# A change to a kernel

A Trainium2 kernel in raw Bass. Each change is traced through the code before it is run; then its result is given, and at the end why.

## The inputs

From the reference program:

~~~python
D_MODEL = 1024
BATCH = 1
SEQ = 1024
DEPTH = 1
CHUNK = 64
Q_BLOCK = 128
PLE_DIM = 256
DEEPNORM_ALPHA = (2 * DEPTH) ** 0.25
DEEPNORM_BETA = (8 * DEPTH) ** -0.25
LN_EPS = 1e-5
RMS_EPS = 1e-6
MIX_WIDTH = D_MODEL
HEAD_DIM = 64
POOL_WIDTH = MIX_WIDTH // 4
POOL_GROUPS = 4
POOL_GROUP_DIM = POOL_WIDTH // POOL_GROUPS
POOL_WINDOWS = (2, 4, 8, 16)
SSD_WIDTH = 3 * MIX_WIDTH // 8
SSD_HEADS = SSD_WIDTH // HEAD_DIM
SSD_GROUPS = 2
SSD_STATE = 128
SSD_CONV = 4
SSD_XBC_WIDTH = SSD_WIDTH + 2 * SSD_GROUPS * SSD_STATE
SB_WIDTH = MIX_WIDTH - POOL_WIDTH - SSD_WIDTH
SB_HEADS = SB_WIDTH // HEAD_DIM
COL_POOL = 0
COL_Z = COL_POOL + POOL_WIDTH
COL_XBC = COL_Z + SSD_WIDTH
COL_DT = COL_XBC + SSD_XBC_WIDTH
COL_Q = COL_DT + SSD_HEADS
COL_K = COL_Q + SB_WIDTH
COL_V = COL_K + SB_WIDTH
IN_COLS = COL_V + SB_WIDTH
D_FF = ((8 * D_MODEL // 3 + 255) // 256) * 256
FFN_CONV = 3
kernel_name = 'hybrid_pool_ssd_stickbreak_deepnorm_trunk'
_drawn_inputs = setup_inputs
def setup_inputs(seed: int = 0) -> dict:
    key = jax.random.key(seed)
    ks = jax.random.split(key, 26)
    def nrm(k, shape, scale):
        return jax.random.normal(k, shape, jnp.float32) * scale
    dt0 = jnp.exp(jax.random.uniform(ks[6], (DEPTH, SSD_HEADS), jnp.float32, np.log(1e-3), np.log(1e-1)))
    return {
        'x': nrm(ks[0], (BATCH, SEQ, D_MODEL), 1.0),
        'p': nrm(ks[1], (DEPTH, BATCH, SEQ, PLE_DIM), 1.0),
        'w_in': nrm(ks[2], (DEPTH, D_MODEL, IN_COLS), D_MODEL ** -0.5),
        'pool_w': nrm(ks[3], (DEPTH, POOL_GROUPS, POOL_GROUP_DIM, POOL_GROUP_DIM), POOL_GROUP_DIM ** -0.5),
        'pool_scale': 1.0 + nrm(ks[4], (DEPTH, POOL_WIDTH), 0.1),
        'ssd_conv_w': nrm(ks[5], (DEPTH, SSD_CONV, SSD_XBC_WIDTH), SSD_CONV ** -0.5),
        'ssd_conv_b': nrm(ks[7], (DEPTH, SSD_XBC_WIDTH), 0.01),
        'ssd_dt_bias': dt0 + jnp.log(-jnp.expm1(-dt0)),
        'ssd_a_log': jnp.log(jax.random.uniform(ks[8], (DEPTH, SSD_HEADS), jnp.float32, 1.0, 16.0)),
        'ssd_d': 1.0 + nrm(ks[9], (DEPTH, SSD_HEADS), 0.1),
        'ssd_norm_w': 1.0 + nrm(ks[10], (DEPTH, SSD_WIDTH), 0.05),
        'w_out': nrm(ks[11], (DEPTH, MIX_WIDTH, D_MODEL), MIX_WIDTH ** -0.5 * DEEPNORM_BETA),
        'ln1_g': 1.0 + nrm(ks[12], (DEPTH, D_MODEL), 0.05),
        'ln1_b': nrm(ks[13], (DEPTH, D_MODEL), 0.01),
        'ffn_w_up': nrm(ks[14], (DEPTH, D_MODEL, 2 * D_FF), D_MODEL ** -0.5),
        'ffn_conv_w': nrm(ks[15], (DEPTH, FFN_CONV, 2 * D_FF), FFN_CONV ** -0.5),
        'ffn_conv_b': nrm(ks[16], (DEPTH, 2 * D_FF), 0.01),
        'ffn_w_down': nrm(ks[17], (DEPTH, D_FF, D_MODEL), D_FF ** -0.5 * DEEPNORM_BETA),
        'ln2_g': 1.0 + nrm(ks[18], (DEPTH, D_MODEL), 0.05),
        'ln2_b': nrm(ks[19], (DEPTH, D_MODEL), 0.01),
        'ple_w_gate': nrm(ks[20], (DEPTH, D_MODEL, D_MODEL), D_MODEL ** -0.5),
        'ple_w_proj': nrm(ks[21], (DEPTH, PLE_DIM, D_MODEL), PLE_DIM ** -0.5 * DEEPNORM_BETA),
    }
def setup_inputs(seed=0):
    import zlib
    import numpy as np
    out = dict(_drawn_inputs(seed))
    spreads = {}
    factors = {'pool_scale': 2.836,
     'ssd_conv_b': 8.0,
     'ssd_d': 2.94,
     'ssd_norm_w': 3.986,
     'ln1_b': 5.434,
     'ffn_conv_b': 8.0,
     'ln2_b': 5.693}
    for name, (base, spread) in spreads.items():
        noise = np.random.default_rng([zlib.crc32(name.encode()), seed]).standard_normal(out[name].shape)
        drawn = base * np.exp(spread * noise) if base else spread * noise
        out[name] = __import__('jax').numpy.asarray(drawn.astype(out[name].dtype))
    for name, factor in factors.items():
        out[name] = (out[name] * factor).astype(out[name].dtype)
    return out
~~~

## The kernel

This version passes the check below. Parts that the changes do not touch are left out, as marked.

~~~python
from contextlib import ExitStack
import numpy as np
import concourse.bass as bass
from concourse import mybir
F32 = mybir.dt.float32
F32R = mybir.dt.float32r
I32 = mybir.dt.int32
SIGN = -2 ** 31
ALU = mybir.AluOpType
ACT = mybir.ActivationFunctionType
P = 128
D = 1024
S = 1024
HALF = 512
KT = D // P
MT = S // P
HEAD = 64
POOL_W = 256
SSD_W = 384
SSD_HEADS = 6
STATE = 128
CONV = 4
FF = 2816
FF_TILES = FF // P
PER_CHUNK = 2
CHUNKS = FF_TILES // PER_CHUNK
FF_CONV = 3
PLE_TILES = 2
ALPHA = 2.0 ** 0.25
LN_EPS = 1e-5
RMS_EPS = 1e-6
SCALE = HEAD ** -0.5
PAIRS = 3
BIG = 3.0e38
NEG = -3.0e4
COL_Z = POOL_W
COL_XBC = COL_Z + SSD_W
COL_DT = COL_XBC + SSD_W + 4 * STATE
COL_Q = COL_DT + SSD_HEADS
COL_K = COL_Q + 384
COL_V = COL_K + 384
H_TILES = ["x0", "x1", "x2", "B0", "B1", "C0", "C1", "z0", "z1", "z2", "p0", "p1"]
WINDOWS = [["v1", "q1", "k1", "x0", "x1", "x2"], ["v2", "q2", "k2", "B0", "B1", "C0"],
           ["dt", "C1", "z0", "z1", "z2", "p0", "p1"]]
IN_TILES = ["v0", "q0", "k0"] + [t for w in WINDOWS for t in w]
IN_COLS = {"q": COL_Q, "k": COL_K, "v": COL_V, "x": COL_XBC, "B": COL_XBC + SSD_W,
           "C": COL_XBC + SSD_W + 2 * STATE, "z": COL_Z, "p": 0}
TURNED = ["v0", "v1", "v2", "dt"]
UNITS = [("in", 0), ("in", 1)] + [("x", i) for i in range(KT)] + [("in", i) for i in range(2, len(IN_TILES))]
OUT_ORDER = [5, 6, 7, 0, 1, 3, 2, 4]
# ... lines 51 to 57 left out
UNIT = {u: n for n, u in enumerate(UNITS)}
RAWS = 2
RINGS = 3
RING_OF = {}
# ... lines 62 to 65 left out
TABLES = ["ident", "ones", "tri_le", "mask_lt", "cap_lt", "cap_le", "neg_ge", "neg_lt",
          "pool_cnt", "rms_0", "rms_1", "rms_2", "from_first", "from_last"]
STEPS = [(g, qh, kb, hd) for g in range(PAIRS) for qh in range(2)
         for kb in range(4 * qh + 3, -1, -1) for hd in range(2)]
NSTEP = len(STEPS)
PER_PAIR = NSTEP // PAIRS
def first_col(n):
    _, qh, kb, _ = STEPS[n]
    return max(0, P * kb - HALF * qh)
def on_diagonal(n):
    _, qh, kb, _ = STEPS[n]
    return kb >= 4 * qh
def ple_item(kind, j):
    return (2 * j if j > 1 else j) + (0 if kind == "gate" else 1 if j > 1 else 2)
def raw_place(n):
    return n if n < UNIT[("x", 0)] else n - KT
# ... lines 82 to 110 left out
PROLOGUE, BY_STEP = projection_plan()
PLACE = {}
for _it in PROLOGUE + [x[0] for s in BY_STEP for x in s]:
    PLACE[(_it[1], _it[2]) if _it[0] != "turn" else ("turn%d" % _it[1], _it[2])] = _it[3]
DONE_AT = [[it for it, part, parts in s if part == parts - 1] for s in BY_STEP]
STARTS = {}
# ... lines 117 to 120 left out
SPLIT_AT = {}
for _r in range(5, len(IN_TILES)):
    SPLIT_AT.setdefault(STARTS[_r - 2] + 1, []).append(_r)
CONV_AT = [26, 31, 36, 50, 54, 58, 63]
DT_AT = 57
SUMS_AT = 2 + next(s for s, d in enumerate(DONE_AT) if any(it[0] == "sums" for it in d))
BY_RING = {r: n for n, r in RING_OF.items()}
QK_ORDER = [(it[1], it[2]) for it in PROLOGUE + [i for d in DONE_AT for i in d]
            if it[0] == "tile" and it[1][0] in "qk"]
TASKS = ["xt0", "xt1", "bt0", "bt1", "xt2", "xt3", "st0", "st1", "st2", "st3", "cb0", "cb1", "cu0", "cu1",
         "cu2", "cu3", "yy0", "cu4", "cu5", "yy1", "po0", "po1", "yy2", "rm0", "sp0", "sp2"]
TAIL = TASKS.index("rm0")
def task_place(name):
    pairs = [t % 4 if t < TAIL else 2 + (t - TAIL) % 2 for t in range(len(TASKS))]
    t = TASKS.index(name)
    return pairs[t], pairs[:t].count(pairs[t])
DTN = MT * SSD_HEADS
PARAM_SIZES = {"conv_w": 28, "conv_b": 7, "pool_scale": 2, "pool_inv": 2, "ssd_d": 3, "norm_w": 3, "dt_bias": DTN,
               "a_log": DTN, "ln1_g": KT, "ln1_b": KT, "ff_w": 3 * 2 * FF_TILES, "ff_b": 2 * FF_TILES}
PARAMS, N_PARAMS = {}, 0
for _k, _n in PARAM_SIZES.items():
    PARAMS[_k] = N_PARAMS
    N_PARAMS += _n
def build(nc, ctx, a, out):
    kb = 1024
    top = [2 * kb]
    def put(name, shape, dt=F32, at=None):
        size = -(-4 * int(np.prod(shape[1:])) // 32) * 32
        if at is None:
            at = top[0]
            top[0] += size
        assert at + size <= 229368, (name, at, size)
        return nc.alloc_sbuf_tensor_at(name, shape, dt, offset=at)
    def sem(name):
        return ctx.enter_context(nc.semaphore(name))
# ... lines 156 to 161 left out
    pool_w = put("pool_w", [P, 2, P])
    par = put("params", [P, N_PARAMS])
    sm = put("small", [P, 10, DTN])
    st = put("ln_stats", [P, MT, 16])
    x0 = top[0]
    xh = put("x_hi", [P, KT, S], F32R)
    xl = put("x_lo", [P, KT, S], F32R)
    mh = put("mix_hi", [P, KT, S], F32R, x0)
    ml = put("mix_lo", [P, KT, S], F32R, x0 + 32 * kb)
    xdt = put("x_dt", [P, MT, SSD_W], F32, x0 + 2 * 4 * kb)
    xw = put("x_weighted", [P, MT, SSD_W], F32, x0 + (32 + 2 * 4) * kb)
    pa = put("pool_a", [P, S], F32, x0 + 32 * kb)
    pb = put("pool_b", [P, S], F32, x0 + 36 * kb)
    slot0 = top[0]
    def over(name, shape, first, dt=F32, of=0):
        assert first + (4 * int(np.prod(shape[1:])) + of * kb) / (4 * kb) <= 28, name
        return put(name, shape, dt, slot0 + (4 * first + of) * kb)
    stage = over("x_stage", [P, KT, S], 0)
    ht = over("h_tiles", [P, len(H_TILES), S], 1)
    sets = [13, 7]
    qh = [over("q_hi%d" % i, [P, S], sets[i], F32R) for i in range(2)]
# ... lines 183 to 192 left out
    sp = over("softplus", [P, HALF], 18, F32, 26)
    sb = over("sb_out", [P, PAIRS, S], 25)
    cv = over("conv", [P, 7, S], 0)
    bn = over("b_natural", [P, 2, MT, P], 13)
# ... lines 197 to 219 left out
    on = over("o_norm", [P, 4, D], 11)
    h2h = over("last_h_hi", [P, PER_CHUNK, S], 15, F32R)
    h2l = over("last_h_lo", [P, PER_CHUNK, S], 17, F32R)
    ps = ctx.enter_context(nc.psum_tensor("ps", [P, 8, HALF], F32))
    def two(i):
        return ps[:, 2 * i:2 * i + 2, :].rearrange("p b n -> p (b n)")
    def table(name):
        return tab[:, TABLES.index(name), :]
    def param(name, i=0, n=1):
        c = PARAMS[name] + i
        return par[:, c:c + n]
    const_in = sem("const_in")
    const_r = sem("const_r")
    x_raw = [sem("x_raw%d" % i) for i in range(KT)]
    raw_in = [sem("raw_in%d" % i) for i in range(RAWS)]
    hi_done = sem("hi_done")
    split_done = sem("split_done")
    barrier = sem("barrier")
    p_full = sem("p_full")
    p_free = [sem("p_free%d" % i) for i in range(2)]
    qk_hi = sem("qk_hi")
    z_full, zs_done, na_done = sem("z_full"), sem("zs_done"), sem("na_done")
    e_done, l_done, lo_done = sem("e_done"), sem("l_done"), sem("lo_done")
    tri_full, u_done, w_done, av_done = sem("tri_full"), sem("u_done"), sem("w_done"), sem("av_done")
    o_out = sem("o_out")
    dve_chain = sem("dve_chain")
    pool_chain = sem("pool_chain")
    dt_v = sem("dt_v")
    dt_a = sem("dt_a")
    tap_done, conv_done, silu_done = sem("tap_done"), sem("conv_done"), sem("silu_done")
    d_full = sem("d_full")
    d_free = [sem("d_free%d" % i) for i in range(4)]
    decay_done = sem("decay_done")
    arg_done, wexp_done, wt_done = sem("arg_done"), sem("wexp_done"), sem("wt_done")
    xdt_done = sem("xdt_done")
    xw_done = sem("xw_done")
    hg_done, sq_done, nrm_done = sem("hg_done"), sem("sq_done"), sem("nrm_done")
    var_done, sqrt_done = sem("var_done"), sem("sqrt_done")
    rms_done = sem("rms_done")
    mixh = sem("mix_hi_done")
    ssd_split = sem("ssd_split")
    sb_split = sem("sb_split")
    pooled = sem("pooled")
    x_in, y_full, y_read, v_eps, v_sqrt = sem("x_in"), sem("y_full"), sem("y_read"), sem("v_eps"), sem("v_sqrt")
    y_norm, t_full, x1_done, x1_split = sem("y_norm"), sem("t_full"), sem("x1_done"), sem("x1_split")
    u_full, u_free, sig_done = sem("u_full"), sem("u_free"), sem("sig_done")
    tap_ff, tap_mid, silu_ff, prod_mid, h_done = (
        sem("tap_ff"), sem("tap_mid"), sem("silu_ff"), sem("prod_mid"), sem("h_done"))
    dn_full, dn_added = sem("dn_full"), sem("dn_added")
    ln_in, o_full, o_eps, o_sqrt, o_aff, o_nrm, o_gain, o_bias = (
        sem("ln_in"), sem("o_full"), sem("o_eps"), sem("o_sqrt"), sem("o_aff"), sem("o_nrm"), sem("o_gain"),
        sem("o_bias"))
    stored = [sem("stored%d" % i) for i in range(4)]
    def meet(eng, k):
        eng.drain().then_inc(barrier, 1)
        eng.wait_ge(barrier, 4 * k)
    def wait_evacuated(eng, p):
        eng.wait_ge(p_free[p % 2], p // 2 + 1)
    def bank_of(p):
        return ps[:, p if p < 4 else p % 2, :]
    def unit_place(n, lo):
        kind, i = UNITS[n]
        if kind == "x":
            return (xl if lo else xh)[:, i, :]
        if kind == "out":
            return (ol if lo else oh)[i][:, :]
        if kind == "p":
            return (pl if lo else ph)[:, i, :]
        if kind == "proj":
            return (pwl if lo else pwh)[:, i, :]
        return (wl if lo else wh)[:, RING_OF[n] % RINGS, :]
    def wait_ring_free(eng, n, it=0):
        if n not in RING_OF or RING_OF[n] < RINGS:
            return
        kind, i = UNITS[BY_RING[RING_OF[n] - RINGS]]
        if kind == "in":
            eng.wait_ge(p_full, PLACE[(IN_TILES[i], 1)] + 1)
        elif kind == "gate":
            eng.wait_ge(u_full, ple_item("gate", i) + 1)
        elif kind == "up":
            eng.wait_ge(u_full, 2 * KT + i + 1 + 4 * it)
        else:
            eng.wait_ge(dn_full, 16 * (i // 2 + 1) + 16 * it)
    def unit_raw(n):
        return stage[:, UNITS[n][1], :] if UNITS[n][0] == "x" else raw[:, n % RAWS, :]
    def hi(n, it=0):
        if UNITS[n][0] == "x":
            nc.scalar.wait_ge(x_raw[UNITS[n][1]], 16)
        else:
            nc.scalar.wait_ge(raw_in[n % RAWS], 16 * (raw_place(n) // RAWS + 1) + 16 * 6 // RAWS * it)
        wait_ring_free(nc.scalar, n, it)
        nc.scalar.activation(unit_place(n, False), unit_raw(n), ACT.Copy).then_inc(hi_done, 1)
    def lo(n, it=0, eng=nc.vector):
        eng.wait_ge(hi_done, n + 1 + 6 * it)
        eng.tensor_tensor(unit_place(n, True), unit_raw(n), unit_place(n, False).bitcast(F32),
                                ALU.subtract).then_inc(split_done, 1)
    def per_head(row, c):
        return sm[:, row, c * SSD_HEADS:(c + 1) * SSD_HEADS].unsqueeze(2).broadcast_to([P, SSD_HEADS, HEAD])
    def heads(ap):
        return ap.rearrange("p (h d) -> p h d", h=SSD_HEADS)
    block = ctx.enter_context(nc.Block())
    @block.sync
    def _(eng):
        def unit_source(n):
            kind, i = UNITS[n]
            return a["u_" + kind][i]
        def load(n):
            if raw_place(n) >= RAWS:
                eng.wait_ge(split_done, n - RAWS + 1 if raw_place(n) >= 2 * RAWS else n - KT - RAWS + 1)
            eng.dma_start(raw[:, n % RAWS, :], unit_source(n)).then_inc(raw_in[n % RAWS], 16)
        def load_x(i):
            eng.dma_start(stage[:, i, :], unit_source(UNIT[("x", i)])).then_inc(x_raw[i], 16)
# ... lines 332 to 336 left out
        eng.dma_start(tab[:, :, :].rearrange("p t n -> p (t n)"), a["tables"]).then_inc(const_in, 16)
        eng.dma_start(par[:, :], a["params"]).then_inc(const_in, 16)
        eng.dma_start(pool_w[:, :, :].rearrange("p t n -> p (t n)"), a["pool_w"]).then_inc(const_in, 16)
        for n in range(UNIT[("in", 2)], UNIT[("out", OUT_ORDER[-1])] + 1):
# ... lines 341 to 370 left out
    def _(eng):
        mm = nc.tensor.matmul
        def three(dst, w_hi, w_lo, x_hi, x_lo, first, last):
            mm(dst, w_hi, x_hi, start=first, stop=False)
            mm(dst, w_hi, x_lo, start=False, stop=False)
            return mm(dst, w_lo, x_hi, start=False, stop=last)
# ... lines 377 to 419 left out
        def suffix(n):
            hd, c0 = STEPS[n][3], first_col(n)
            first = STEPS[n][2] == 4 * STEPS[n][1] + 3
            eng.wait_ge(lo_done, n + 1)
            dst = ps[:, 4 + hd, c0:]
            mm(dst, neg_ge[:, :], sph[:, n % 3, c0:], start=first, stop=False, skip_group_check=True)
            mm(dst, neg_ge[:, :], spl[:, n % 3, c0:], start=False, stop=True,
               skip_group_check=True).then_inc(tri_full, 1)
# ... lines 428 to 456 left out
        for it in PROLOGUE[4:]:
# ... lines 458 to 471 left out
        def bank_pair(name):
            pair, before = task_place(name)
            if before and name[:2] == "sp":
                eng.wait_ge(var_done, 1)
            elif before:
                eng.wait_ge(d_free[pair], before)
            return two(pair)
        def turn(dst, src):
            return nc.tensor.transpose(dst, src, table("ident"))
        def evacuated(name):
            pair, before = task_place(name)
            eng.wait_ge(d_free[pair], before + 1)
# ... lines 484 to 500 left out
        for name in TASKS:
# ... lines 502 to 516 left out
            elif kind == "po":
                eng.wait_ge(pooled, 2)
            elif kind == "rm":
                eng.wait_ge(sq_done, 2)
# ... lines 521 to 583 left out
        def back(m):
            eng.wait_ge(y_norm, m + 1)
            if m >= 2:
                eng.wait_ge(x1_done, m - 1)
            dst = two(2 + m % 2)
            for kt in range(KT):
                last = turn(dst[:, kt * P:(kt + 1) * P], yn[:, m % 2, kt * P:(kt + 1) * P])
            last.then_inc(t_full, 1)
# ... lines 592 to 596 left out
        def column_tile(item, slot, n, it=0, halves=(0, 1)):
            eng.wait_ge(split_done, n + 1 + 6 * it)
            for h in halves:
                s_ = slice(h * HALF, (h + 1) * HALF)
                for kt in range(KT):
                    c = slice(kt * P, (kt + 1) * P)
                    last = three(two(item % 2)[:, s_], wh[:, slot, c], wl[:, slot, c], mh[:, kt, s_], ml[:, kt, s_],
                                 kt == 0, kt == KT - 1)
            if 1 in halves:
                last.then_inc(u_full, 1)
        def gate_item(j, halves=(0, 1)):
            n = UNIT[("gate", j)]
            column_tile(ple_item("gate", j), RING_OF[n] % RINGS, n, 0, halves)
        def proj_item(j):
            dst = two(ple_item("proj", j) % 2)
            c = slice(j * P, (j + 1) * P)
            for h in range(2):
                s_ = slice(h * HALF, (h + 1) * HALF)
                for i in range(PLE_TILES):
                    last = three(dst[:, s_], pwh[:, i, c], pwl[:, i, c], ph[:, i, s_], pl[:, i, s_],
                                 i == 0, i == PLE_TILES - 1)
            last.then_inc(u_full, 1)
# ... lines 619 to 638 left out
        def up(t, n, it=0):
            if t == 0:
                eng.wait_ge(sig_done, KT)
            else:
                eng.wait_ge(u_free, 2 * KT + t - 1 + 4 * it)
            column_tile(2 * KT + t, RING_OF[n] % RINGS, n, it)
        def turn_back(m):
            if m in (0, MT // 2):
                eng.wait_ge(dn_added, 16 * (CHUNKS - 1) + 8 + 8 * (m // 4))
            if m == 0:
                eng.wait_ge(u_free, 2 * KT + 4 * CHUNKS)
            elif m >= 2:
                eng.wait_ge(o_nrm, m - 1)
            for kt in range(KT):
                last = turn(two(m % 2)[:, kt * P:(kt + 1) * P], acc[:, kt, m * P:(m + 1) * P])
            last.then_inc(o_full, 1)
        def down(n, d, it=0, by_half=False):
            hi_, lo_ = (h2h, h2l) if by_half else (hh, hl)
            def part(k, i, first, last):
                j, h = (k % 8, k // 8) if by_half else (k // 2, k % 2)
                s_, c = slice(h * HALF, (h + 1) * HALF), slice(j * P, (j + 1) * P)
                slot = (RING_OF[n] + i) % RINGS
                return three(ps[:, 4 + k % 4, :], wh[:, slot, c], wl[:, slot, c], hi_[:, i, s_], lo_[:, i, s_],
                             first, last)
# ... lines 663 to 681 left out
        def chunk(c, n, it=0):
            up(4 * c, n, it)
            down(n + 1, 16 * (c - 1), it)
            for t in (1, 2, 3):
                up(4 * c + t, n + 2 + t, it)
# ... lines 687 to 697 left out
    def _(eng):
        act = nc.scalar.activation
        def evacuate(it):
# ... lines 701 to 706 left out
            if kind == "turn":
                act(vn[name % 2][:, 4 * h:4 * h + 4, :].rearrange("p m n -> p (m n)"), bank,
                    ACT.Copy).then_inc(p_free[p % 2], 1)
            elif name in H_TILES:
                if name == "p1":
                    for hh_ in range(2):
                        wait_evacuated(eng, PLACE[("turn3", hh_)])
                act(ht[:, H_TILES.index(name), s_], bank, ACT.Copy).then_inc(p_free[p % 2], 1)
            elif name in TURNED:
                g = TURNED.index(name)
                if g:
                    for hh_ in range(2):
                        wait_evacuated(eng, PLACE[("turn%d" % (g - 1), hh_)])
                act(vt[:, s_], bank, ACT.Copy).then_inc(p_free[p % 2], 1)
            else:
                g = int(name[1])
                act((qh if name[0] == "q" else kh)[g % 2][:, s_], bank, ACT.Copy).then_inc(qk_hi, 1)
        for n in range(UNIT[("in", 2)]):
            hi(n)
        eng.wait_ge(const_in, 48)
        act(neg_ge[:, :], table("neg_ge"), ACT.Copy)
        act(neg_lt[:, :], table("neg_lt"), ACT.Copy).then_inc(const_r, 1)
        nc.scalar.preload_act_table_set("natural_log_exp_and_others")
        hi(UNIT[("in", 2)])
        for it in PROLOGUE[:4]:
# ... lines 732 to 734 left out
        for it in PROLOGUE[4:]:
            evacuate(it)
        for n in range(-2, NSTEP + 1):
# ... lines 738 to 747 left out
            if 0 <= n + 2 < NSTEP:
                k, c0 = n + 2, first_col(n + 2)
                eng.wait_ge(z_full, k + 1)
                if k >= 3:
                    eng.wait_ge(u_done, k - 2)
                act(zs[:, k % 3, c0:], ps[:, 2 + k % 2, c0:], ACT.Copy, scale=SCALE).then_inc(zs_done, 1)
            for it in (DONE_AT[n - 1] if 1 <= n <= NSTEP else []):
                evacuate(it)
            for r in SPLIT_AT.get(n, []):
                hi(UNIT[("in", r)])
            if n in CONV_AT:
# ... lines 759 to 761 left out
                if j:
                    eng.wait_ge(conv_done, j)
                act(cv[:, j, :], ht[:, j, :], ACT.Identity, scale=param("conv_w", 4 * j + 3),
                    bias=param("conv_b", j)).then_inc(tap_done, 1)
            if n == DT_AT + 1:
                eng.wait_ge(dt_v, 1)
                act(sm[:, 2, :], sm[:, 1, :], ACT.Exp).then_inc(dt_a, 1)
                eng.wait_ge(dt_a, 1)
                act(sm[:, 2, :], sm[:, 2, :], ACT.Ln, bias=1.0)
                act(sm[:, 4, :], param("a_log", 0, DTN), ACT.Exp).then_inc(dt_a, 1)
            if n == SUMS_AT:
                eng.wait_ge(decay_done, 1)
                act(sm[:, 8, :], sm[:, 8, :], ACT.Exp).then_inc(dt_a, 1)
                act(sm[:, 9, :], sm[:, 7, :], ACT.Exp).then_inc(dt_a, 1)
            if n >= 1 and STEPS[n - 1][2] == 0 and STEPS[n - 1][3] == 1:
                g, q_half = STEPS[n - 1][:2]
                eng.wait_ge(av_done, n)
                act(sb[:, g, q_half * HALF:(q_half + 1) * HALF], ps[:, 6 + q_half, :],
                    ACT.Copy).then_inc(o_out, 1)
            if n == NSTEP - 1:
                eng.wait_ge(conv_done, 7)
                for j in range(3):
                    act(cv[:, j, :], cv[:, j, :], ACT.Silu).then_inc(silu_done, 1)
        meet(eng, 1)
        def task(name):
            eng.wait_ge(d_full, TASKS.index(name) + 1)
            pair = task_place(name)[0]
            return two(pair), d_free[pair]
        for j in (3, 4):
            act(cv[:, j, :], cv[:, j, :], ACT.Silu).then_inc(silu_done, 1)
        for g in range(2):
            src, free = task("bt%d" % g)
            act(bn[:, g, :, :].rearrange("p m n -> p (m n)"), src, ACT.Copy).then_inc(free, 1)
        for j in (5, 6):
            act(cv[:, j, :], cv[:, j, :], ACT.Silu).then_inc(silu_done, 1)
        for j in range(3):
            act(ht[:, 7 + j, :], ht[:, 7 + j, :], ACT.Silu).then_inc(silu_done, 1)
        for g in range(2):
            src, free = task("cb%d" % g)
            act(cb[:, g, :], src, ACT.Copy).then_inc(free, 1)
        def exponents(h):
            eng.wait_ge(arg_done, h + 1)
            if h >= 4:
                eng.wait_ge(d_full, TASKS.index("yy0") + 1)
            elif h >= 2:
                eng.wait_ge(sb_split, 3)
                eng.wait_ge(d_full, TASKS.index("st3") + 1)
            act(wt[h // 2 % 2][:, h % 2, :], tmp[:, :], ACT.Exp).then_inc(wexp_done, 1)
            src, free = task("cu%d" % h)
            act(ce[h // 2 % 2][:, h % 2, :], src, ACT.Exp).then_inc(free, 1)
        def squared(i):
            eng.wait_ge(hg_done, i + 1)
            act(cv[:, 3 + i, :], cv[:, i, :], ACT.Square).then_inc(sq_done, 1)
        nc.scalar.preload_act_table_set("natural_log_exp_and_others")
        for h in range(SSD_HEADS):
            exponents(h)
        squared(0)
        eng.wait_ge(d_full, TASKS.index("yy1") + 1)
        hi(UNIT[("out", 5)])
        hi(UNIT[("out", 6)])
        for k in range(2):
            src, free = task("po%d" % k)
            act(mh[:, k, :], src, ACT.Copy, scale=param("pool_scale", k)).then_inc(mixh, 1)
        squared(1)
        hi(UNIT[("out", 7)])
        squared(2)
        nc.scalar.preload_act_table(ACT.Sqrt)
        for k in (0, 1):
            hi(UNIT[("out", k)])
        eng.wait_ge(var_done, 1)
        act(tmp[:, :], tmp[:, :], ACT.Sqrt).then_inc(sqrt_done, 1)
        for k, unit in enumerate(OUT_ORDER[5:]):
            hi(UNIT[("out", unit)])
            i = (1, 0, 2)[k]
            eng.wait_ge(nrm_done, k + 1)
            act(mh[:, 2 + i, :], cv[:, i, :], ACT.Copy).then_inc(mixh, 1)
        def gain_bias(m):
            eng.wait_ge(t_full, m + 1)
            for kt in range(KT):
                last = act(acc[:, kt, m * P:(m + 1) * P], two(2 + m % 2)[:, kt * P:(kt + 1) * P], ACT.Identity,
                           scale=param("ln1_g", kt), bias=param("ln1_b", kt))
            last.then_inc(x1_done, 1)
        hi(UNIT[("gate", 0)])
        hi(UNIT[("gate", 1)])
        for m in range(MT):
            eng.wait_ge(v_eps, m + 1)
            act(st[:, m, 15:16], st[:, m, 14:15], ACT.Sqrt).then_inc(v_sqrt, 1)
            if m >= 2:
                gain_bias(m - 2)
        gain_bias(MT - 2)
# ... lines 852 to 864 left out
        def tap(c, t, it=0):
            item = 2 * KT + 4 * c + t
            eng.wait_ge(u_full, item + 1 + 4 * it)
            if c or t >= 2:
                eng.wait_ge(h_done, 2 * c + t // 2 + 2 * it)
            w, b = PARAMS["ff_w"] + 3 * (4 * c + t) + 2, PARAMS["ff_b"] + 4 * c + t
            act(cf[:, t % 2, :], two(item % 2), ACT.Identity, scale=column(w, 12, it),
                bias=column(b, 4, it)).then_inc(tap_ff, 1)
        def column(c, step, it):
            return par[:, c:c + 1] if isinstance(it, int) else par[:, bass.ds(c + step * it, 1)]
        def gate(c, i, it=0):
            eng.wait_ge(u_free, 2 * KT + 4 * c + 2 * i + 1 + 4 * it)
            act(cf[:, 0, :], cf[:, 0, :], ACT.Silu).then_inc(silu_ff, 1)
# ... lines 878 to 887 left out
        def chunk(c, n, it=0):
# ... lines 889 to 925 left out
    def _(eng):
        v = nc.vector
        chained = [0]
        def link(ins):
            chained[0] += 1
            ins.then_inc(dve_chain, 1)
            eng.wait_ge(dve_chain, chained[0])
        def evacuate(it):
            kind, name, h, p = it
            if kind == "sums":
# ... lines 936 to 938 left out
                wait_evacuated(eng, p)
                v.tensor_tensor(sm[:, 8, :], sm[:, 7, :], sm[:, 6, :], ALU.subtract).then_inc(decay_done, 1)
            elif kind == "turn" and name == 3:
                eng.wait_ge(p_full, p + 1)
                f = slice(4 * h * SSD_HEADS, 4 * (h + 1) * SSD_HEADS)
                by_tile = lambda ap: ap.rearrange("p (m n) -> p m n", m=4)
                v.tensor_tensor(by_tile(sm[:, 0, f]), by_tile(ps[:, p % 2, :])[:, :, 0:SSD_HEADS],
                                by_tile(param("dt_bias", 4 * h * SSD_HEADS, 4 * SSD_HEADS)),
                                ALU.add).then_inc(p_free[p % 2], 1)
            elif kind == "tile" and name[0] in "qk":
                g, s_ = int(name[1]), slice(h * HALF, (h + 1) * HALF)
                eng.wait_ge(qk_hi, QK_ORDER.index((name, h)) + 1)
                hi_, lo_ = (qh, ql) if name[0] == "q" else (kh, kl)
                v.tensor_tensor(lo_[g % 2][:, s_], bank_of(p), hi_[g % 2][:, s_].bitcast(F32),
                                ALU.subtract).then_inc(p_free[p % 2], 1)
        for n in range(UNIT[("in", 2)] + 1):
            lo(n)
        eng.wait_ge(const_in, 48)
        for it in PROLOGUE[:4]:
# ... lines 958 to 960 left out
        for it in PROLOGUE[4:]:
            evacuate(it)
        for n in range(-2, NSTEP + 1):
            if 0 <= n < NSTEP:
                c0, hd = first_col(n), STEPS[n][3]
                eng.wait_ge(tri_full, n + 1)
                if n >= 2:
                    eng.wait_ge(av_done, n - 1)
                ins = v.tensor_tensor(u[:, n % 2, c0:], zs[:, n % 3, c0:], ps[:, 4 + hd, c0:], ALU.add)
                if on_diagonal(n):
                    link(ins)
                    d = u[:, n % 2, c0:c0 + P]
                    ins = v.tensor_tensor(d, d, table("cap_lt"), ALU.min)
                ins.then_inc(u_done, 1)
            if 0 <= n + 1 < NSTEP:
                k, c0 = n + 1, first_col(n + 1)
                eng.wait_ge(l_done, k + 1)
                if k:
                    eng.wait_ge(lo_done, k)
                link(v.scalar_tensor_tensor(out=sp[:, c0:], in0=zs[:, k % 3, c0:], scalar=0.0,
                                            in1=na[:, k % 2, c0:], op0=ALU.max, op1=ALU.add))
                if on_diagonal(k):
                    d = sp[:, c0:c0 + P]
                    link(v.tensor_tensor(d, d, table("mask_lt"), ALU.mult))
                if k >= 3:
                    eng.wait_ge(av_done, k - 2)
                link(v.tensor_copy(sph[:, k % 3, c0:], sp[:, c0:]))
                v.tensor_tensor(spl[:, k % 3, c0:], sp[:, c0:], sph[:, k % 3, c0:].bitcast(F32),
                                ALU.subtract).then_inc(lo_done, 1)
            if 0 <= n + 2 < NSTEP:
                k, c0 = n + 2, first_col(n + 2)
                eng.wait_ge(zs_done, k + 1)
                v.tensor_scalar(na[:, k % 2, c0:].bitcast(I32), zs[:, k % 3, c0:].bitcast(I32), SIGN, None,
                                ALU.bitwise_or).then_inc(na_done, 1)
            for it in (DONE_AT[n - 1] if 1 <= n <= NSTEP else []):
# ... lines 996 to 998 left out
            for j, at in enumerate(CONV_AT):
                b = n - at
                if 1 <= b < CONV:
                    if b == 1:
                        eng.wait_ge(tap_done, j + 1)
                    ins = v.scalar_tensor_tensor(out=cv[:, j, b:], in0=ht[:, j, :S - b],
                                                 scalar=param("conv_w", 4 * j + 3 - b), in1=cv[:, j, b:],
                                                 op0=ALU.mult, op1=ALU.add)
                    if b < CONV - 1:
                        link(ins)
                    else:
                        ins.then_inc(conv_done, 1)
            if n == DT_AT:
                wait_evacuated(eng, PLACE[("turn3", 1)])
                v.tensor_scalar(sm[:, 1, :].bitcast(I32), sm[:, 0, :].bitcast(I32), SIGN, None,
                                ALU.bitwise_or).then_inc(dt_v, 1)
            if n == DT_AT + 2:
                eng.wait_ge(dt_a, 2)
                link(v.scalar_tensor_tensor(out=sm[:, 3, :], in0=sm[:, 0, :], scalar=0.0, in1=sm[:, 2, :],
                                            op0=ALU.max, op1=ALU.add))
                v.scalar_tensor_tensor(out=sm[:, 5, :], in0=sm[:, 3, :], scalar=-1.0, in1=sm[:, 4, :],
                                       op0=ALU.mult, op1=ALU.mult).then_inc(dt_v, 1)
        meet(eng, 1)
        def task(name):
            eng.wait_ge(d_full, TASKS.index(name) + 1)
            pair = task_place(name)[0]
            return two(pair), d_free[pair]
        def evacuated(name):
            pair, before = task_place(name)
            eng.wait_ge(d_free[pair], before + 1)
        eng.wait_ge(dt_a, 4)
        for k in range(4):
            src, free = task("xt%d" % k)
            for c in range(2):
                ch = 2 * k + c
                ins = v.tensor_tensor(heads(xdt[:, ch, :]), heads(src[:, c * HALF:c * HALF + SSD_W]),
                                      per_head(3, ch), ALU.mult)
                (ins.then_inc(free, 1) if c else ins.then_inc(xdt_done, 1))
        def argument(h):
            src, _ = task("cu%d" % h)
            if h:
                eng.wait_ge(wexp_done, h)
            for c in range(MT):
                t = slice(c * P, (c + 1) * P)
                ins = v.scalar_tensor_tensor(out=tmp[:, t], in0=src[:, t],
                                             scalar=sm[:, 6, c * SSD_HEADS + h:c * SSD_HEADS + h + 1],
                                             in1=table("cap_le"), op0=ALU.subtract, op1=ALU.min)
            ins.then_inc(arg_done, 1)
        def decayed(h):
            g = h // 3
            w, c_ = wt[h // 2 % 2][:, h % 2, :], ce[h // 2 % 2][:, h % 2, :]
            eng.wait_ge(wexp_done, h + 1)
            v.tensor_tensor(w, w, cb[:, g, :], ALU.mult)
            evacuated("cu%d" % h)
            v.tensor_tensor(c_, c_, cv[:, 5 + g, :], ALU.mult).then_inc(wt_done, 1)
        def gated(i):
            src, free = task("yy%d" % i)
            eng.wait_ge(silu_done, 10)
            v.scalar_tensor_tensor(out=cv[:, i, :], in0=cv[:, i, :], scalar=param("ssd_d", i), in1=src,
                                   op0=ALU.mult, op1=ALU.add).then_inc(free, 1)
            evacuated("yy%d" % i)
            v.tensor_tensor(cv[:, i, :], cv[:, i, :], ht[:, 7 + i, :], ALU.mult).then_inc(hg_done, 1)
        for k in range(4):
            src, free = task("st%d" % k)
            for c in range(2 if k < 3 else 1):
                ch = 2 * k + c
                if ch == 0:
                    eng.wait_ge(pool_chain, 1)
                link(v.tensor_tensor(heads(hs[:, ch + 1, :]), heads(hs[:, ch, :]), per_head(9, ch), ALU.mult))
                ins = v.tensor_tensor(hs[:, ch + 1, :], hs[:, ch + 1, :], src[:, c * HALF:c * HALF + SSD_W], ALU.add)
                if c or k == 3:
                    ins.then_inc(free, 1)
                    evacuated("st%d" % k)
                else:
                    link(ins)
        argument(0)
        for g in range(PAIRS):
            v.tensor_copy(mh[:, 5 + g, :], sb[:, g, :]).then_inc(mixh, 1)
        argument(1)
        decayed(0)
        argument(2)
        decayed(1)
        argument(3)
        decayed(2)
        gated(0)
        argument(4)
        decayed(3)
        argument(5)
        decayed(4)
        gated(1)
        decayed(5)
        for k in range(2):
            src, free = task("po%d" % k)
            eng.wait_ge(mixh, 4 + k)
            v.scalar_tensor_tensor(out=ml[:, k, :], in0=src, scalar=param("pool_scale", k),
                                   in1=mh[:, k, :].bitcast(F32), op0=ALU.mult, op1=ALU.subtract).then_inc(free, 1)
        gated(2)
        eng.wait_ge(split_done, UNIT[("out", 7)])
        lo(UNIT[("out", 7)])
        def normalised(k):
            i = (1, 0, 2)[k]
            src = task("sp%d" % i)[0] if k else tmp[:, :]
            v.scalar_tensor_tensor(out=cv[:, i, :], in0=cv[:, i, :], scalar=param("norm_w", i), in1=src,
                                   op0=ALU.mult, op1=ALU.mult).then_inc(nrm_done, 1)
        def mix_lo(k):
            i = (1, 0, 2)[k]
            eng.wait_ge(mixh, 6 + k)
            v.tensor_tensor(ml[:, 2 + i, :], cv[:, i, :], mh[:, 2 + i, :].bitcast(F32),
                            ALU.subtract).then_inc(ssd_split, 1)
        lo(UNIT[("out", 0)])
        src, free = task("rm0")
        v.tensor_scalar(tmp[:, :], src, 1.0 / (SSD_W // 2), RMS_EPS, ALU.mult, ALU.add).then_inc(var_done, 1)
        lo(UNIT[("out", 1)])
        eng.wait_ge(sqrt_done, 1)
        for h in range(2):
            s_ = slice(h * HALF, (h + 1) * HALF)
            v.reciprocal(tmp[:, s_], tmp[:, s_]).then_inc(rms_done, 1)
        eng.wait_ge(rms_done, 2)
        normalised(0)
# ... lines 1118 to 1126 left out
        lo(UNIT[("gate", 1)])
        def statistics(m, rows):
            v.bn_stats(st[:, m, 0:6], rows[:, 0:HALF])
            link(v.bn_stats(st[:, m, 6:12], rows[:, HALF:D]))
            link(v.bn_aggr(st[:, m, 12:14], st[:, m, 0:12]))
            return v.tensor_scalar(st[:, m, 14:15], st[:, m, 13:14], LN_EPS, None, ALU.add)
        def split_x1(m):
            eng.wait_ge(x1_done, m + 1)
            t = slice(m * P, (m + 1) * P)
            link(v.tensor_copy(mh[:, :, t], acc[:, :, t]))
            v.tensor_tensor(ml[:, :, t], acc[:, :, t], mh[:, :, t].bitcast(F32), ALU.subtract).then_inc(x1_split, 1)
        for m in range(MT):
            eng.wait_ge(y_full, m + 1)
# ... lines 1140 to 1142 left out
            v.scalar_tensor_tensor(out=yn[:, m % 2, :], in0=xn[:, :], scalar=ALPHA, in1=two(m % 2),
                                   op0=ALU.mult, op1=ALU.add).then_inc(y_read, 1)
            eng.wait_ge(y_read, m + 1)
            statistics(m, yn[:, m % 2, :]).then_inc(v_eps, 1)
            if 2 <= m < MT - 1:
                split_x1(m - 2)
            eng.wait_ge(v_sqrt, m + 1)
            link(v.reciprocal(st[:, m, 15:16], st[:, m, 15:16]))
            v.tensor_scalar(yn[:, m % 2, :], yn[:, m % 2, :], st[:, m, 12:13], st[:, m, 15:16], ALU.subtract,
                            ALU.mult).then_inc(y_norm, 1)
        split_x1(MT - 3)
        split_x1(MT - 2)
# ... lines 1155 to 1160 left out
        for j in range(KT):
            item = ple_item("proj", j)
            eng.wait_ge(sig_done, j + 1)
            eng.wait_ge(u_full, item + 1)
            v.tensor_tensor(sig[:, j % 2, :], sig[:, j % 2, :], two(item % 2), ALU.mult).then_inc(u_free, 1)
            eng.wait_ge(u_free, 2 * j + 1)
            v.scalar_tensor_tensor(out=acc[:, j, :], in0=acc[:, j, :], scalar=ALPHA, in1=sig[:, j % 2, :],
                                   op0=ALU.mult, op1=ALU.add).then_inc(u_free, 1)
            lo(UNIT[("gate", j + 3)] if j + 3 < KT else FFN0 + j + 3 - KT)
        def column(c, step, it):
            return par[:, c:c + 1] if isinstance(it, int) else par[:, bass.ds(c + step * it, 1)]
        def conv(c, t, it=0):
            item = 2 * KT + 4 * c + t
            src = two(item % 2)
            w = PARAMS["ff_w"] + 3 * (4 * c + t)
            eng.wait_ge(tap_ff, 4 * c + t + 1 + 4 * it)
            v.scalar_tensor_tensor(out=cf[:, t % 2, 1:], in0=src[:, :S - 1], scalar=column(w + 1, 12, it),
                                   in1=cf[:, t % 2, 1:], op0=ALU.mult, op1=ALU.add).then_inc(tap_mid, 1)
            eng.wait_ge(tap_mid, 4 * c + t + 1 + 4 * it)
            v.scalar_tensor_tensor(out=cf[:, t % 2, 2:], in0=src[:, :S - 2], scalar=column(w, 12, it),
                                   in1=cf[:, t % 2, 2:], op0=ALU.mult, op1=ALU.add).then_inc(u_free, 1)
        def product(c, i, it=0):
            eng.wait_ge(silu_ff, 2 * c + i + 1 + 2 * it)
            eng.wait_ge(u_free, 2 * KT + 4 * c + 2 * i + 2 + 4 * it)
            v.tensor_tensor(hf[:, :], cf[:, 0, :], cf[:, 1, :], ALU.mult).then_inc(prod_mid, 1)
            eng.wait_ge(prod_mid, 2 * (2 * c + i) + 1 + 4 * it)
            last = c == CHUNKS - 1
            hi_, lo_ = (h2h, h2l) if last else (hh, hl)
            if c and not last:
                eng.wait_ge(dn_full, 16 * c + 16 * it)
            v.tensor_copy(hi_[:, i, :], hf[:, :]).then_inc(prod_mid, 1)
            eng.wait_ge(prod_mid, 2 * (2 * c + i) + 2 + 4 * it)
            v.tensor_tensor(lo_[:, i, :], hf[:, :], hi_[:, i, :].bitcast(F32), ALU.subtract).then_inc(h_done, 1)
        def add_down(c, it=0, by_half=False, ks=range(16)):
            for k in ks:
                eng.wait_ge(dn_full, 16 * c + k + 1 + 16 * it)
                j, h = (k % 8, k // 8) if by_half else (k // 2, k % 2)
                dst = acc[:, j, h * HALF:(h + 1) * HALF]
                if k == 0:
                    eng.wait_ge(u_free, 2 * KT)
                    if c:
                        eng.wait_ge(dn_added, 16 * c + 16 * it)
                v.tensor_tensor(dst, dst, ps[:, 4 + k % 4, :], ALU.add).then_inc(dn_added, 1)
        lo(FFN0 + 3)
        conv(0, 0)
# ... lines 1206 to 1213 left out
        def chunk(c, n, it=0):
# ... lines 1215 to 1239 left out
        lo(n + 5)
        conv(c, 3)
        product(c, 1)
        add_down(c - 1, ks=range(8))
        lo(n + 6)
        add_down(c - 1, ks=range(8, 16))
        lo(n + 7)
        for k in range(12):
            add_down(CHUNKS - 1, 0, True, [k])
        eng.wait_ge(ln_in, 32)
        def gain(m):
            eng.wait_ge(o_nrm, m + 1)
            v.tensor_tensor(on[:, m % 4, :], on[:, m % 4, :], lng[:, :], ALU.mult).then_inc(o_gain, 1)
        for m in range(MT):
            eng.wait_ge(o_full, m + 1)
            statistics(m, two(m % 2)).then_inc(o_eps, 1)
            if m < 4:
                add_down(CHUNKS - 1, 0, True, [12 + m])
            if m:
                gain(m - 1)
            eng.wait_ge(o_sqrt, m + 1)
            link(v.reciprocal(st[:, m, 13:14], st[:, m, 15:16]))
            v.scalar_tensor_tensor(out=st[:, m, 12:13], in0=st[:, m, 12:13], scalar=-1.0, in1=st[:, m, 13:14],
                                   op0=ALU.mult, op1=ALU.mult).then_inc(o_aff, 1)
        gain(MT - 1)
    @block.gpsimd
    def _(eng):
        g = nc.gpsimd
        chained = [0]
        def link(ins):
            chained[0] += 1
            ins.then_inc(pool_chain, 1)
            eng.wait_ge(pool_chain, chained[0])
        def doubled(dst, src, k, rows):
            g.tensor_copy(dst[rows, :k], src[rows, :k])
            link(g.tensor_tensor(dst[rows, k:], src[rows, k:], src[rows, :S - k], ALU.add))
        meet(eng, 1)
        g.memset(hs[:, 0, :], 0.0).then_inc(pool_chain, 1)
        chained[0] += 1
        eng.wait_ge(dt_a, 4)
        for ch in range(MT):
            if ch % 2:
                pair, before = task_place("xt%d" % (ch // 2))
                eng.wait_ge(d_free[pair], before + 1)
            else:
                eng.wait_ge(xdt_done, ch // 2 + 1)
            g.tensor_tensor(heads(xw[:, ch, :]), heads(xdt[:, ch, :]), per_head(8, ch),
                            ALU.mult).then_inc(xw_done, 1)
        for k in range(PAIRS):
            eng.wait_ge(mixh, k + 1)
            g.tensor_tensor(ml[:, 5 + k, :], sb[:, k, :], mh[:, 5 + k, :].bitcast(F32),
                            ALU.subtract).then_inc(sb_split, 1)
        every, upper, lower = slice(0, P), slice(HEAD, P), slice(0, HEAD)
        for i in range(2):
            x_ = ht[:, 10 + i, :]
            doubled(pa, ht[:, 10 + i, :], 1, every)
            s_, d_, k = pa, pb, 2
            if i == 1:
                doubled(pb, pa, 2, every)
                doubled(pa, pb, 4, every)
                k = 8
            g.tensor_copy(pb[lower, :], pa[lower, :])
            doubled(pb, pa, k, upper)
            link(g.tensor_tensor(pb[:, 0:16], pb[:, 0:16], table("pool_cnt")[:, 16 * i:16 * i + 16], ALU.mult))
            link(g.tensor_scalar(pb[:, :], pb[:, :], param("pool_inv", i), None, ALU.mult))
            g.tensor_tensor(x_, pb[:, :], x_, ALU.subtract).then_inc(pooled, 1)
            eng.wait_ge(pooled, i + 1)
        for k in OUT_ORDER[:2]:
            lo(UNIT[("out", k)], eng=g)
        eng.wait_ge(ln_in, 32)
        for m in range(MT):
            eng.wait_ge(o_gain, m + 1)
            g.tensor_tensor(on[:, m % 4, :], on[:, m % 4, :], lnb[:, :], ALU.add).then_inc(o_bias, 1)
def _tiles(w):
    n = w.shape[1] // P
    return w.reshape(KT, P, n, P).transpose(2, 1, 0, 3).reshape(n, P, D)
def _tables():
    i, j = np.arange(P)[:, None], np.arange(P)[None, :]
    one = lambda c: np.broadcast_to(c, (P, P)).astype(np.float32)
    cnt = np.ones((P, P), np.float32)
    for tile in range(2):
        for half in range(2):
            w = (2, 4, 8, 16)[2 * tile + half]
            cnt[HEAD * half:HEAD * half + HEAD, 16 * tile:16 * tile + 16] = w / np.minimum(np.arange(16) + 1, w)
    t = {"ident": one(i == j), "ones": one(i >= 0), "tri_le": one(i <= j), "mask_lt": one(i < j),
         "cap_lt": np.where(i < j, BIG, NEG), "cap_le": np.where(i <= j, BIG, NEG),
         "neg_ge": -one(i >= j), "neg_lt": -one(i < j),
         "rms_0": one(j < HEAD), "rms_1": one((i < HEAD) == (j < HEAD)), "rms_2": one(j >= HEAD),
         "from_first": one(i == 0), "from_last": one(i == P - 1), "pool_cnt": cnt}
    return np.concatenate([t[k].astype(np.float32) for k in TABLES], axis=1)
def _columns(v):
    return v.reshape(-1, P).T
def kernel(**inputs):
    import concourse.bacc as bacc
    from concourse.bass_utils import run_bass_kernel_spmd
    g = {k: np.asarray(v) for k, v in inputs.items()}
    w_in = g["w_in"][0]
    dt_cols = np.pad(w_in[:, COL_DT:COL_Q], ((0, 0), (0, P - SSD_HEADS)))
    cols = np.concatenate([dt_cols if t == "dt" else
                           w_in[:, IN_COLS[t[0]] + P * int(t[1]):IN_COLS[t[0]] + P * int(t[1]) + P]
# ... lines 1340 to 1345 left out
    for k in range(4):
        r = slice(HEAD * (k % 2), HEAD * (k % 2) + HEAD)
        pool[r, k // 2, r] = g["pool_w"][0, k]
    pool_inv = np.repeat(np.array([[1 / 2, 1 / 8], [1 / 4, 1 / 16]], np.float32), HEAD, axis=0)
    lanes = lambda v, n: np.broadcast_to(np.tile(v, n), (P, n * len(v)))
    cw = g["ssd_conv_w"][0].reshape(CONV, 7, P).transpose(2, 1, 0).reshape(P, 28)
    fw = g["ffn_conv_w"][0].reshape(FF_CONV, 2 * FF_TILES, P).transpose(2, 1, 0)[:, order].reshape(P, -1)
    fb = _columns(g["ffn_conv_b"][0])[:, order]
    params = {"conv_w": cw, "conv_b": _columns(g["ssd_conv_b"][0]), "pool_scale": _columns(g["pool_scale"][0]),
              "pool_inv": pool_inv, "ssd_d": _columns(np.repeat(g["ssd_d"][0], HEAD)),
              "norm_w": _columns(g["ssd_norm_w"][0]), "dt_bias": lanes(g["ssd_dt_bias"][0], MT),
              "a_log": lanes(g["ssd_a_log"][0], MT), "ln1_g": _columns(g["ln1_g"][0]),
# ... lines 1358 to 1368 left out
    aps = {k: nc.dram_tensor(k, v.shape, mybir.dt.from_np(v.dtype), kind="ExternalInput").ap()
           for k, v in arrays.items()}
    out = nc.dram_tensor("out", (S, D), F32, kind="ExternalOutput").ap()
# ... lines 1372 to 1376 left out
~~~

## The check

Each version is built for the chip and then run in the instruction-level simulator with its race detector on. The run must end, and the outputs must be finite and agree with the reference within bounds. A version can fail by a data race, a semaphore race, a deadlock, NaN or inf, wrong values, a read of memory that it has not written, or a refusal by the build. The simulator fills memory that was never written with NaN and refuses most reads of bytes that still belong to an earlier tile.

## Change 1, to the kernel above

~~~diff
--- before.py
+++ after.py
@@ -259,6 +259,8 @@
     mixh = sem("mix_hi_done")
     ssd_split = sem("ssd_split")
     sb_split = sem("sb_split")
+    pool_sum = sem("pool_sum")
+    pool_scaled = sem("pool_scaled")
     pooled = sem("pooled")
     x_in, y_full, y_read, v_eps, v_sqrt = sem("x_in"), sem("y_full"), sem("y_read"), sem("v_eps"), sem("v_sqrt")
     y_norm, t_full, x1_done, x1_split = sem("y_norm"), sem("t_full"), sem("x1_done"), sem("x1_split")
@@ -813,8 +815,17 @@
             eng.wait_ge(hg_done, i + 1)
             act(cv[:, 3 + i, :], cv[:, i, :], ACT.Square).then_inc(sq_done, 1)
         nc.scalar.preload_act_table_set("natural_log_exp_and_others")
+        def pool_mean(i):
+            eng.wait_ge(pool_sum, i + 1)
+            for src, rows in ((pa, slice(0, HEAD)), (pb, slice(HEAD, P))):
+                inv = par[rows, PARAMS["pool_inv"] + i:PARAMS["pool_inv"] + i + 1]
+                last = act(pb[rows, :], src[rows, :], ACT.Copy, scale=inv)
+            last.then_inc(pool_scaled, 1)
+        pool_mean(0)
         for h in range(SSD_HEADS):
             exponents(h)
+            if h == 2:
+                pool_mean(1)
         squared(0)
         eng.wait_ge(d_full, TASKS.index("yy1") + 1)
         hi(UNIT[("out", 5)])
@@ -1058,6 +1069,8 @@
                                    op0=ALU.mult, op1=ALU.add).then_inc(free, 1)
             evacuated("yy%d" % i)
             v.tensor_tensor(cv[:, i, :], cv[:, i, :], ht[:, 7 + i, :], ALU.mult).then_inc(hg_done, 1)
+        for g in range(PAIRS):
+            v.tensor_copy(mh[:, 5 + g, :], sb[:, g, :]).then_inc(mixh, 1)
         for k in range(4):
             src, free = task("st%d" % k)
             for c in range(2 if k < 3 else 1):
@@ -1072,8 +1085,6 @@
                 else:
                     link(ins)
         argument(0)
-        for g in range(PAIRS):
-            v.tensor_copy(mh[:, 5 + g, :], sb[:, g, :]).then_inc(mixh, 1)
         argument(1)
         decayed(0)
         argument(2)
@@ -1270,9 +1281,13 @@
             chained[0] += 1
             ins.then_inc(pool_chain, 1)
             eng.wait_ge(pool_chain, chained[0])
-        def doubled(dst, src, k, rows):
-            g.tensor_copy(dst[rows, :k], src[rows, :k])
-            link(g.tensor_tensor(dst[rows, k:], src[rows, k:], src[rows, :S - k], ALU.add))
+        def doubled(dst, src, k, rows, done=None):
+            link(g.tensor_copy(dst[rows, :k], src[rows, :k]))
+            ins = g.tensor_tensor(dst[rows, k:], src[rows, k:], src[rows, :S - k], ALU.add)
+            if done is None:
+                link(ins)
+            else:
+                ins.then_inc(done, 1)
         meet(eng, 1)
         g.memset(hs[:, 0, :], 0.0).then_inc(pool_chain, 1)
         chained[0] += 1
@@ -1285,25 +1300,24 @@
                 eng.wait_ge(xdt_done, ch // 2 + 1)
             g.tensor_tensor(heads(xw[:, ch, :]), heads(xdt[:, ch, :]), per_head(8, ch),
                             ALU.mult).then_inc(xw_done, 1)
+        every, upper = slice(0, P), slice(HEAD, P)
+        def mean_and_rest(i):
+            eng.wait_ge(pool_scaled, i + 1)
+            link(g.tensor_tensor(pb[:, 0:16], pb[:, 0:16], table("pool_cnt")[:, 16 * i:16 * i + 16], ALU.mult))
+            g.tensor_tensor(ht[:, 10 + i, :], pb[:, :], ht[:, 10 + i, :], ALU.subtract).then_inc(pooled, 1)
+            eng.wait_ge(pooled, i + 1)
+        doubled(pa, ht[:, 10, :], 1, every)
+        doubled(pb, pa, 2, upper, pool_sum)
         for k in range(PAIRS):
             eng.wait_ge(mixh, k + 1)
             g.tensor_tensor(ml[:, 5 + k, :], sb[:, k, :], mh[:, 5 + k, :].bitcast(F32),
                             ALU.subtract).then_inc(sb_split, 1)
-        every, upper, lower = slice(0, P), slice(HEAD, P), slice(0, HEAD)
-        for i in range(2):
-            x_ = ht[:, 10 + i, :]
-            doubled(pa, ht[:, 10 + i, :], 1, every)
-            s_, d_, k = pa, pb, 2
-            if i == 1:
-                doubled(pb, pa, 2, every)
-                doubled(pa, pb, 4, every)
-                k = 8
-            g.tensor_copy(pb[lower, :], pa[lower, :])
-            doubled(pb, pa, k, upper)
-            link(g.tensor_tensor(pb[:, 0:16], pb[:, 0:16], table("pool_cnt")[:, 16 * i:16 * i + 16], ALU.mult))
-            link(g.tensor_scalar(pb[:, :], pb[:, :], param("pool_inv", i), None, ALU.mult))
-            g.tensor_tensor(x_, pb[:, :], x_, ALU.subtract).then_inc(pooled, 1)
-            eng.wait_ge(pooled, i + 1)
+        mean_and_rest(0)
+        doubled(pa, ht[:, 11, :], 1, every)
+        doubled(pb, pa, 2, every)
+        doubled(pa, pb, 4, every)
+        doubled(pb, pa, 8, upper, pool_sum)
+        mean_and_rest(1)
         for k in OUT_ORDER[:2]:
             lo(UNIT[("out", k)], eng=g)
         eng.wait_ge(ln_in, 32)
~~~

### Trace

1. Hunks in order.
- Hunk 1: two new semaphores, `pool_sum` and `pool_scaled`.
- Hunk 2 (ScalarE): new `pool_mean(i)` waits on `pool_sum`, writes `pb[0:64]` from `pa` and `pb[64:128]` in place, with scale `pool_inv`, and increments `pool_scaled`. It is called before `exponents(0)` and after `exponents(2)`.
- Hunks 3 and 4 (VectorE): the three copies `mh[:, 5 + g, :] <- sb` (semaphore `mixh`) move from after `argument(0)` to before the `st` loop.
- Hunk 5 (GpSimd): `doubled` links its copy and can end on a given semaphore.
- Hunk 6 (GpSimd): the pooling loop is unrolled, its first two `doubled` calls move ahead of the `sb_split` loop, the `pb[lower]` copy and the `pool_inv` multiply are removed, and `mean_and_rest` is added.

2. Bytes, in KiB from `x0`. `pa` is 32..36, `pb` 36..40, `ml[:, k]` is 32+4k..36+4k. So `pa` is `ml[:, 0]` and `pb` is `ml[:, 1]`. `xw` is 40..52, `ml[:, 5..7]` 52..64. `xdt` is 8..20, `mh[:, 5..7]` 20..32. The moved copies overlap neither `xdt`, `xw`, `pa` nor `pb`. Does `mh[:, 5..7]` (old `xh`) or `sb` have a pending access? Both predate `meet(eng, 1)`, which VectorE has passed. The earlier position is safe.

3. Semaphore `pool_chain`. The memset gives 1, and VectorE holds `eng.wait_ge(pool_chain, 1)` at `ch == 0`. Can a different increment meet it? The next increment is the linked copy in `doubled(pa, ht[:, 10, :], 1, every)`, now giving 2. GpSimd itself waits only for `chained[0]` = 2, which needs both. The Trainium skill, "GPSIMD Engine Reference", warns that consecutive Pool instructions are no barrier between cores. Eight waited `xw` multiplies lie between them, and the printed passing code also has later link increments with no wait for value 1, so the new copy adds no new kind of ambiguity. This stays a small residual risk.

4. Counts of `pool_chain` afterwards: calls give 2,3 | 4, then `pool_sum`=1 | 5 (`pool_cnt`) | 6,7 | 8,9 | 10,11 | 12, then `pool_sum`=2 | 13. Every link waits on its own value.

5. Tile 0 data. `pa` = window-2 sums on all 128 partitions, both parts linked. `doubled(pb, pa, 2, upper, pool_sum)`: the copy of `pb[64:, :2]` is linked, then the add of `pb[64:, 2:]` increments `pool_sum`. So value 1 covers the copy as well. `pool_mean(0)` reads `pa[0:64]` and `pb[64:128]`, both written, and writes all of `pb`. `pb[0:64]` is first written by ScalarE under the name `pb` before GpSimd reads it.

6. Only `last` increments `pool_scaled`. Is the lower-half write covered? The Trainium skill, "PSUM — Partial Sum Buffer", states ScalarE's queue is strict FIFO; `gain_bias` and `argument` use the same last-only signal. The two activations touch disjoint partitions, so there is no read-after-write between them. `mean_and_rest` waits `pool_scaled >= i + 1` before touching `pb`.

7. Tile 1. `doubled(pa, ht[:, 11, :], 1, every)` overwrites `pa`, which ScalarE read: it follows the wait `pool_scaled >= 1`. `doubled(pb, pa, 2, every)` overwrites `pb`, last read by the subtract, closed by `eng.wait_ge(pooled, 1)`. Then `pa` = window 8, `pb[64:]` = window 16; `pb[0:64]` holds window-4 sums and is overwritten by `pool_mean(1)` from `pa[0:64]`. Its last GpSimd reader, `doubled(pa, pb, 4, every)`, is linked before `pool_sum` reaches 2. `pool_sum` 2 can only follow 1, since `pool_scaled >= 1` lies between.

8. Values. `pool_inv` rows 0..63 are 1/2, 1/8; rows 64..127 are 1/4, 1/16. Windows are 2/4 and 8/16, matching. The order of `pool_inv` and `pool_cnt` is swapped; the inverses are powers of two, so the product is unchanged.

9. Operand legality. `act(..., ACT.Copy, scale=param("pool_scale", k))` shows Copy taking a pointer scale. Here `inv` is `[64, 1]` on the same `rows` as input and output, starting at partition 0 or 64, all fp32 SBUF. Copy is filler in every table set per the Trainium skill, "ScalarE: Activation LUTs", so `natural_log_exp_and_others` serves. `par` was waited by `const_in >= 48`.

10. Deadlock at `pool_mean(0)`? It needs `pool_sum >= 1`. GpSimd gets there after `dt_a >= 4` (ScalarE, before the meet) and the `xw` loop, which needs `xdt_done` and `d_free` of `xt0..xt3` from VectorE's first loop. Those need TensorE tasks 0,1,4,5; `xt2`, `xt3` reuse pairs 0,1 freed by VectorE, and `bt0`, `bt1` are evacuated earlier on ScalarE. Nothing depends on ScalarE past `pool_mean(0)`. ScalarE earlier waits on `cb0`, `cb1` (tasks 10, 11), as before.

11. GpSimd continues: `mixh >= 1..3` comes from the moved copies, issued right after the `xt` loop with no wait on ScalarE. `sb_split` reaches 3, then `pool_scaled >= 1`. In the old position the copies followed `argument(0)`, which has no ScalarE exponent wait either. `mixh` values 4, 5 come from `po0`, `po1`, which follow `exponents(2)`'s `sb_split >= 3`, so values 1..3 remain VectorE's alone.

12. Deadlock at `pool_mean(1)`? ScalarE has done `exponents(0..2)`; `h = 2` needs `sb_split >= 3` (step 11), `st3` and `arg_done >= 3`. `pool_sum >= 2` needs only `pool_scaled >= 1` and GpSimd's own links. `pooled >= 2` gates TensorE's `po0` (task 20), consumed by ScalarE after `pool_mean(1)`. VectorE's `argument(4)` needs `wexp_done >= 4`, only delayed. No cycle appears. The TensorE task waits at lines 502 to 516 are left out.

13. Did the move drop an ordering? `exponents(h >= 2)` waits `sb_split >= 3` before writing `wt[1]`, which protects `sb` readers: the copies precede `mixh`, which precedes `sb_split`. For `h = 0, 1` the `wt[0]`, `ce[0]` placements are left out; the copies now finish earlier relative to `arg_done`, not later. New readers and writers of `pa`/`pb` on ScalarE must precede VectorE's write of `ml[:, 0..1]`: that write waits on `task("po0")`, TensorE waits `pooled >= 2`, and GpSimd waited `pool_scaled >= 2` before that. The chain holds. The earlier `pa`, `pb` writes land on old `xl` bytes, after the meet. `ht[:, 10]` was written before the meet.

14. Removed lines. The link after the `pool_inv` multiply is replaced by `pool_scaled`; the `pool_cnt` link now directly precedes the subtract, which reads those 16 columns. `lo(..., eng=g)` still follows `wait_ge(pooled, 2)`.

15. Weighing. No race, cycle or value change follows from the printed lines. The riskiest new access is ScalarE's in-place write of `pb`, closed by `eng.wait_ge(pool_sum, i + 1)` before it and `eng.wait_ge(pool_scaled, i + 1)` after it. Residual risks are the last-only increment in step 6 and the count in step 3. The version is expected to pass.

Verdict before the run: it passes the check (chance of passing: 85 in 100).

### Result

The version failed with a data race.

~~~text
RaceCondition: Serialization hazard (Pool instruction with Q7 core 0 reading SBUF partitions 64-79 then Pool instruction with Q7 core 4 reading SBUF partitions 64-79): the earlier instruction is Pool instruction #18 and engine Pool is only synchronized with Pool instructions through #17 when the current instruction issues; two Q7 cores both reading, or both writing, the same 16 SBUF partitions at the same time can corrupt data and hang the Pool engine (seen on trn2 hardware). Make the Pool engine wait for the earlier instruction's completion before it issues the current one.
Earlier instruction:
I-8800 :  PL TensorTensor wait:S[pool_chain]>=4 out=[dt.float32@pool_b_66_set+65538:[[1024, 64], [1, 1022]]] in=[dt.float32@pool_a_65_set+65538:[[1024, 64], [1, 1022]], dt.float32@pool_a_65_set+65536:[[1024, 64], [1, 1022]]] op=AluOpType.add  update:S[pool_sum]++1
Current instruction:
I-8802 :  PL TensorTensor wait:S[mix_hi_done]>=1 out=[dt.float32r@mix_lo_62_set+5120:[[8192, 128], [1, 1024]]] in=[dt.float32@sb_out_86_set:[[3072, 128], [1, 1024]], dt.float32@mix_hi_61_set+5120:[[8192, 128], [1, 1024]]] op=AluOpType.subtract  update:S[sb_split]++1
~~~

## Trying a fix

The message sets Pool instruction #18, the window-4 add of `doubled(pb, pa, 2, upper, pool_sum)`, against the first `sb_split` subtract. The add starts at partition 64, so its Q7 core 0 serves partitions 64-79; the subtract starts at partition 0, so its core 4 serves the same ones. The add's own wait, `pool_chain` >= 4, covers the linked copy before it. Its completion goes only to `pool_sum`, and the subtract waits only for `mixh` >= 1, which VectorE raises independently. The new `done` branch of `doubled` set this off by dropping the wait inside `link`. A Pool wait for `pool_sum` >= 1 is needed before the `sb_split` loop. After the second such add, `mean_and_rest(1)` waits for `pool_scaled` >= 2, which ScalarE raises after waiting for `pool_sum` >= 2, so that place is closed.

~~~diff
--- before.py
+++ after.py
@@ -1309,4 +1309,5 @@
         doubled(pa, ht[:, 10, :], 1, every)
         doubled(pb, pa, 2, upper, pool_sum)
+        eng.wait_ge(pool_sum, 1)
         for k in range(PAIRS):
             eng.wait_ge(mixh, k + 1)
~~~

GpSimd now holds the first subtract until the add on partitions 64 to 127 has completed, so the two core assignments cannot overlap. The wait needs only GpSimd's own add and cannot close a cycle. The second increment of `pool_sum` comes later in GpSimd's order and behind `pool_scaled` >= 1, so it races with neither wait for 1. The remaining risk is a second fault behind this one, in the new ScalarE accesses to `pa` and `pb` or at a left-out wait. Chance of passing: 86 in 100.

The patched version passed the check.

The run confirms that one wait for `pool_sum` >= 1 closes the fault, and the check reports nothing behind it; the patched version was not run on a chip. The patch cures the fault. It gives up only the overlap of the upper add with the first `sb_split` subtract, and all that the change moved or handed to ScalarE stays. The second upper add, left to the wait for `pool_scaled` >= 2, passed without a wait of its own.

## Why change 1 failed

The rule comes from the message: two Pool instructions in flight together must not have different Q7 cores reading, or writing, the same 16 partitions. It concerns partitions, not bytes, so it holds for two instructions whose tensors do not overlap.

In the passing kernel the upper add ended in `link(...)`, so GpSimd waited for its completion before issuing anything else.

The message reports corruption and hangs on trn2; the chip case is not run.

The trace in hindsight. No step paired the upper add with its next neighbour on GpSimd. Step 5 followed it only to ScalarE: "the add of `pb[64:, 2:]` increments `pool_sum`". Step 11, "GpSimd continues: `mixh >= 1..3` comes from the moved copies", checked for deadlock and semaphore counts, and did not ask whether the first subtract needs the upper add to be complete. Step 14, "Removed lines", listed the link after the `pool_inv` multiply but missed that `done` drops `link(ins)` from the add.

Step 3 cited the warning that Pool instructions are no barrier between cores, but applied it only to `pool_chain`. Its comparison with the passing code was also wrong. There GpSimd's first `link` came after `mixh` >= 1, which VectorE raised after its own wait for `pool_chain` >= 1. After the change no printed line puts the linked copy behind that wait. It relies on the copy completing after the memset: each core takes its share of the memset first.

The counts of step 4 hold. The residual risks of steps 3 and 6 both stand in the patched version, so the checker does not object to them. Step 15's "No race" was false. It also named the wrong place as the riskiest: the message faults no access of ScalarE to `pb`, but a pair on GpSimd that its residual risks do not list.

To carry over. When a change replaces a GpSimd instruction's wait on its own completion with a signal to another engine, compare its partition range with those of the GpSimd instructions that follow it, up to the next GpSimd wait that covers its completion. If one of them overlaps it but starts at a different partition (0 against 64 here), and both read or both write the shared partitions, such a wait or an explicit drain on GpSimd must come between them, even when the tensors differ.
